# A change to a kernel

A Trainium2 kernel in raw Bass. Each change is traced through the code before it is run; then its result is given, and at the end why.

## The inputs

From the reference program:

~~~python
D_MODEL = 1024
BATCH = 1
SEQ = 256
DEPTH = 1
D_MIX = D_MODEL
HEAD_DIM = 64
RET_WIDTH = D_MIX // 2
SB_WIDTH = D_MIX - RET_WIDTH
N_RET_HEADS = RET_WIDTH // HEAD_DIM
N_SB_HEADS = SB_WIDTH // HEAD_DIM
RET_CHUNK = 128
SB_BLOCK = 128
ROPE_BASE = 10000.0
IN_COLS = 4 * RET_WIDTH + 3 * SB_WIDTH
N_KEYS = 128
N_EXPERTS = N_KEYS * N_KEYS
PEER_HEADS = 8
PEER_TOPK = 16
PEER_QDIM = 256
PEER_HALF = PEER_QDIM // 2
PEER_BLOCK = 128
EPS = 1e-6
N_ATTN_HEADS = 8
N_KV_GROUPS = 2
HEADS_PER_GROUP = N_ATTN_HEADS // N_KV_GROUPS
ATTN_WIDTH = N_ATTN_HEADS * HEAD_DIM
CONV_WIDTH = D_MODEL - ATTN_WIDTH
KV_WIDTH = N_KV_GROUPS * HEAD_DIM
N_BRANCH = 3
CMP_BLOCK = 32
CMP_STRIDE = 16
CMP_HIDDEN = 4 * HEAD_DIM
SEL_BLOCK = 64
SEL_TOPK = 16
WINDOW = 512
Q_BLOCK = 128
CONV_K = 3
D_FF = 4 * D_MODEL
IN_WIDTH = ATTN_WIDTH + 6 * KV_WIDTH + N_BRANCH * N_ATTN_HEADS + 3 * CONV_WIDTH
NEG = -1e30
FORCE_BONUS = 1e4
_drawn_inputs = setup_inputs
def setup_inputs(seed=0):
    out = dict(first_inputs(seed))
    for name, value in second_inputs(seed + 1).items():
        if name != "x":
            out[name + "_2"] = value
    return out
def setup_inputs(seed=0):
    import zlib
    import numpy as np
    out = dict(_drawn_inputs(seed))
    spreads = {}
    factors = {'g_mix_norm_2': 3.368,
     'g_q_2': 8.0,
     'g_k_2': 8.0,
     'b_cmp1_2': 8.0,
     'b_cmp2_2': 38.911,
     'g_out_2': 4.856,
     'g_ffn_norm_2': 4.425}
    for name, (base, spread) in spreads.items():
        noise = np.random.default_rng([zlib.crc32(name.encode()), seed]).standard_normal(out[name].shape)
        drawn = base * np.exp(spread * noise) if base else spread * noise
        out[name] = __import__('jax').numpy.asarray(drawn.astype(out[name].dtype))
    for name, factor in factors.items():
        out[name] = (out[name] * factor).astype(out[name].dtype)
    return out
~~~

## The kernel

This version passes the check below. Parts that the changes do not touch are left out, as marked.

~~~python
from contextlib import ExitStack
import numpy as np
import concourse.bass as bass
from concourse import mybir
ALU = mybir.AluOpType
ACT = mybir.ActivationFunctionType
AX = mybir.AxisListType
F32 = mybir.dt.float32
F32R = mybir.dt.float32r
U32 = mybir.dt.uint32
I32 = mybir.dt.int32
P = 128
NB = 2
T = NB * P
D = 1024
KC = D // P
HD = 64
NH = 8
HW = NH * HD
CHUNK = 512
SLOT = KC * CHUNK
PARTS = 4
PART = SLOT // PARTS
RING = 2
# ... lines 25 to 27 left out
NKEY = 128
NE = NKEY * NKEY
EF = CHUNK // NKEY
# ... lines 31 to 43 left out
DFF = 4096
# ... lines 45 to 54 left out
def constants():
    i = np.arange(P)
    parts = {
# ... lines 58 to 74 left out
    parts["freq"] = np.tile(np.float32(10000.0) ** (-np.arange(half, dtype=np.float32) / np.float32(half)), (P, 1))
    parts["iota"] = np.tile(np.arange(NKEY), (P, 1))
    at, out = 0, []
# ... lines 78 to 92 left out
R_Q, R_K, R_V, R_G, S_Q, S_K, S_V = range(7)
WIN = (S_Q, S_K, R_Q, R_K, S_V, R_V, R_G)
ADA_FIRST = 4
ADA_SECOND = (6, 7, 8, 9)
ADA_GATE1 = (4, 5)
ADA_GATE2 = (10, 11)
ADA = ADA_SECOND + ADA_GATE1 + ADA_GATE2
GROUPS = CHUNK // P
M_SHIFT, M_SCALE, M_SHIFT2, M_SCALE2 = 0, KC, 3 * KC, 4 * KC
G_1, G_2, G_MIX, G_OUT, G_FFN = range(5)
STREAM = (
# ... lines 104 to 111 left out
NTH = {(k, j): n for n, (k, j, _) in enumerate(STREAM)}
def emptied():
    found, count, place = {}, {"act": 0, "dve": 0}, 0
# ... lines 115 to 125 left out
EMPTIED = emptied()
# ... lines 127 to 129 left out
        self.eng, self.sem, self.n = eng, sem, 0
# ... lines 131 to 137 left out
def two_blocks(nc, a, out, stop=None):
    ctx = ExitStack()
    with ctx:
        def sb(name, shape, dt=F32):
            return ctx.enter_context(nc.sbuf_tensor(name, shape, dt))
        def sem(name):
            return ctx.enter_context(nc.semaphore(name))
# ... lines 145 to 150 left out
        pages = sb("pages", [P, 4 * D])
# ... lines 152 to 154 left out
        modc = sb("modc", [P, 5 * KC])
# ... lines 156 to 161 left out
        adab = sb("adab", [P, 6 * KC])
# ... lines 163 to 165 left out
        st = sb("st", [P, 10, 16])
# ... lines 167 to 186 left out
        ps = ctx.enter_context(nc.psum_tensor("ps", [P, 8, 512], F32))
# ... lines 188 to 195 left out
        proj = arena[:, 0:NB * 3584].rearrange("p (b n) -> p b n", b=NB)
        qT = arena[:, 7168:8192].rearrange("p (c t) -> p c t", c=4)
        kT = arena[:, 8192:9216].rearrange("p (c t) -> p c t", c=4)
        tiles = arena[:, 9216:15360].rearrange("p (k n) -> p k n", k=4)
        ada_places = [pages[:, :], arena[:, 0:4096], arena[:, 4096:8192], arena[:, 8192:12288]]
        trig = arena[:, 15360:15488].rearrange("p (f b n) -> p f b n", f=2, b=NB)
        ang = late[:, 512:576].rearrange("p (b n) -> p b n", b=NB)
        turns = late[:, 576:704].rearrange("p (f b n) -> p f b n", f=2, b=NB)
# ... lines 204 to 219 left out
        acts = [v.rearrange("p (f t) -> p f t", f=EF) for v in
# ... lines 221 to 257 left out
        pcT = spare[:, 1024:1536].rearrange("p (b g t) -> p b g t", b=NB, g=NG)
        pcs = spare[:, 1536:1792].rearrange("p (c n) -> p c n", n=CSTEP)
        cst = spare[:, 1792:1840].rearrange("p (k c) -> p k c", k=3)
        uT = arena[:, 4096:6144].rearrange("p (s f t) -> p s f t", s=2, f=4)
        ld_ident, ld_const, ld_x, ld_pos, ld_c, ld_gain, ld_early, ld_keys, ld_gates, ld_late, ld_cmp = (
# ... lines 263 to 268 stand in the diff
        split_lo = sem("split_lo")
        split_lo_pool = sem("split_lo_pool")
# ... lines 271 to 277 stand in the diff
        late_free ksum zrms zstd kv_ready kv_copied blk_ready hdn hdn_out kcmp kvar kstd kcn_ready vcmp_out kct_copied
        s_done s_max p_ready p_masked p_sum pt_done pt_out o_done o_out cs_done c_max c_exp c_ready c_tr c_out co_done co_out
        u_ready u_shifted conv_out fvar fstd relu_done u2_ready fin x_out stored choose0 choose1""".split()
        S = {n: sem(n) for n in names}
        gates_stored = [sem(f"gates_stored{k}") for k in range(2)]
        gates_landed = [sem(f"gates_landed{k}") for k in range(2)]
        block = ctx.enter_context(nc.Block())
# ... lines 285 to 294 stand in the diff
        sum_place.update({j: spare[:, D + n * CHUNK:D + (n + 1) * CHUNK] for n, j in enumerate(ADA_GATE2)})
        def summed(j):
            return list(sum_place).index(j) + 1
        def stands(eng, kind, j):
            n = NTH[kind, j]
            if kind in RAW:
                eng.wait_ge(w_used, RAW_BEFORE[n + 1])
            else:
                eng.wait_ge(parts_used, SPLIT_BEFORE[n + 1])
        def slot_left(eng, n):
            if STREAM[n][0] in RAW:
                eng.wait_ge(w_used, RAW_BEFORE[n + 1])
            elif n in BY_POOL:
                eng.wait_ge(split_lo_pool, SPLIT_BEFORE[n + 1] - POOL0)
            else:
                eng.wait_ge(split_lo, rests(SPLIT_BEFORE[n + 1]))
# ... lines 311 to 314 left out
        def part_of(kind, raw, u, cols=CHUNK):
# ... lines 316 to 319 left out
        def split_part(kind, v, u, cols=CHUNK):
# ... lines 321 to 353 left out
        @block.sync
        def _(sp):
            sp.dma_start(csilu[:, 0, :], a["c"]).then_inc(ld_c, 16)
            sp.dma_start(adab[:, :], a["ada_b"]).then_inc(ld_c, 16)
            sp.dma_start(adab_rows[:, :], a["ada_b_rows"]).then_inc(ld_c, 16)
# ... lines 359 to 375 stand in the diff
                if n >= RING:
                    slot_left(sp, n - RING)
                cols = slice(j * CHUNK, (j + 1) * CHUNK)
                if kind == "dn":
                    src, dst = a["peer_down"][j * P:(j + 1) * P, :], slot
                elif kind == "cmp":
                    src = a["w_cmp1"][j].rearrange("(m p) n -> p m n", p=P)
                    dst = slot.rearrange("p (m n) -> p m n", n=CF)
                elif kind == "down":
                    src = a["w_down"][cols, :].rearrange("(f p) n -> p f n", p=P)
                    dst = slot.rearrange("p (f n) -> p f n", n=D)
                else:
                    w = a[{"win": "w_in", "wout": "w_out", "wq": "w_query", "win2": "w_in2",
                           "wo": "w_o", "up": "w_up"}[kind]]
                    last = min((j + 1) * CHUNK, w.shape[1])
                    src = w[:, j * CHUNK:last].rearrange("(k p) n -> p k n", p=P)
# ... lines 392 to 398 stand in the diff
            sp.dma_start(const[:, hi:], a["const"][:, hi:]).then_inc(ld_const, 16)
            sp.dma_start(posi[:, :], a["positions"].rearrange("(b p) -> p b", p=P),
                         allow_slow_non_contiguous=True).then_inc(ld_pos, 16)
            sp.dma_start(spare[:, :], a["decay"]).then_inc(ld_early, 16)
            sp.dma_start(rgain, a["ret_gain"].partition_broadcast(P)).then_inc(ld_early, 16)
            for k, name in enumerate(("sb_q", "sb_k", "sb_out", "g_q")):
                sp.dma_start(small[:, k, :], a[name].partition_broadcast(P)).then_inc(ld_early, 16)
            sp.dma_start(small[:, 4:7, :].rearrange("p k d -> p (k d)"),
                         a["g_k"].partition_broadcast(P)).then_inc(ld_early, 16)
            sp.dma_start(peT[:, :, :], a["pe"]).then_inc(ld_cmp, 16)
# ... lines 409 to 421 stand in the diff
                weights(n)
            def expert_slots(i, k):
                down, up = slot_parts(i)
                if has_down(i):
                    par, _ = ring_turn(i, 0)
                    if isinstance(i, int):
                        slot_left(sp, NTH["dn", i + LEAD] - RING)
                    elif k == 0:
                        slot_left(sp, down_next - RING)
                        sp.wait_ge(split_lo, rests(down - PARTS))
                    else:
                        sp.wait_ge(split_lo, rests(down - PARTS))
# ... lines 434 to 438 left out
                sp.wait_ge(split_lo, rests(up - PARTS))
# ... lines 440 to 446 left out
            sp.wait_ge(S["late_free"], 1)
            sp.dma_start(late[:, 0:3 * HW], a["conv_w"].partition_broadcast(P)).then_inc(ld_late, 16)
            for n in range(first_late + RING, len(STREAM)):
                weights(n)
            for b in range(NB):
                sp.wait_ge(S["x_out"], b + 1)
                sp.dma_start(out[b * P:(b + 1) * P, :], x_tok[:, b, :]).then_inc(S["stored"], 16)
            sp.wait_ge(S["stored"], 16 * NB)
        @block.tensor
        def _(pe):
            def slot(n, inner):
                pe.wait_ge(w_in_slot[n % RING], 16 * (n // RING + 1))
# ... lines 459 to 476 stand in the diff
            def ada_bias(j, bank):
                pe.matmul(ps[:, bank, :], ident[0:12, j:j + 1].to_broadcast([12, P]), adab_rows[:, :],
                          start=False, stop=True).then_inc(S["ada_used"], 1)
            def ada_gate1(j, bank):
                w = ada_landed(pe, j)
                for k in range(KC):
                    pe.matmul(ps[:, bank, :], csilu[:, 1, k:k + 1].to_broadcast([P, P]), w[:, k, :],
                              start=(k == 0), stop=False)
                ada_bias(j, bank)
            def ada_gate2(j, bank):
                pe.wait_ge(S["ada_summed"], summed(j))
# ... lines 488 to 513 left out
            def row_part(u, first, last):
                hi, lo = (v[:, u, :].rearrange("p (s n) -> p s n", n=512) for v in (w_hi, w_lo))
                for b in range(NB):
                    t = slice(b * P, (b + 1) * P)
                    for half in range(2):
                        o = ps[:, 4 + 2 * b + half, :]
                        pe.matmul(o, a_hi[:, u, t], hi[:, half, :], start=first, stop=False, skip_group_check=True)
# ... lines 521 to 530 stand in the diff
                    token_part(kind, u, bank, width(kind, j))
            def by_columns(kind, j):
                n = NTH[kind, j]
                bank = free_banks(n)
                for u in range(PARTS):
                    split_landed(n, u)
                    column_part(bank, u)
            def turn_round(src, what):
# ... lines 539 to 542 left out
                mm.then_inc(S["tr_done"], 1)
            def turn_h(count, src, scale=lambda b, k: b):
                for b in range(NB):
                    pe.wait_ge(S["h_ready"], count - 1 + b)
                    for k in range(KC):
                        at = 4 * 512 + k * T + b * P
                        mm = pe.matmul(psf[:, at:at + P], src(b, k), diag[:, scale(b, k), :], start=True, stop=True)
                        if b == 1 and k % 4 == 3:
                            mm.then_inc(S["h_turned"], 1)
            def turn_x(count):
                turn_h(count, lambda b, k: x_tok[:, b, k * P:(k + 1) * P])
            def h_stands(rounds, half):
                pe.wait_ge(S["h_split"], 2 * rounds - 1 + half)
            def copied(r):
                pe.wait_ge(S["tr_copied_act"], r)
                pe.wait_ge(S["tr_copied_dve"], r)
            def head_scores(bank, b4):
                for n, (jb, ib) in enumerate(PAIRS):
                    for c in range(4):
                        lo = HD * b4
                        mm = pe.matmul(ps[:, bank + n, c * P:(c + 1) * P], kT[lo:lo + HD, c, jb * P:(jb + 1) * P],
                                       qT[lo:lo + HD, c, ib * P:(ib + 1) * P], start=True, stop=True)
                return mm
            def head_values(bank, tile, v, b4):
                for hh in range(4):
                    col = (2 * hh + b4) * HD
                    w = [tile[:, n * 512 + hh * P:n * 512 + (hh + 1) * P] for n in range(3)]
                    pe.matmul(ps[:, bank, hh * HD:(hh + 1) * HD], w[0], v[:, 0, col:col + HD], start=True, stop=True)
                    at = 4 * HD + hh * HD
                    pe.matmul(ps[:, bank, at:at + HD], w[1], v[:, 0, col:col + HD], start=True, stop=False)
                    mm = pe.matmul(ps[:, bank, at:at + HD], w[2], v[:, 1, col:col + HD], start=False, stop=True)
                return mm
            def log_stays(b4):
                ls = tiles[:, 2 * b4 + 1, :].rearrange("p (k n) -> p k n", k=3)
                pe.wait_ge(S["sb_ls"], b4 + 1)
                pe.matmul(ps[:, 4, :], con("after"), ls[:, 0, :], start=True, stop=True)
                pe.matmul(ps[:, 5, :], con("after"), ls[:, 1, :], start=True, stop=False)
                pe.matmul(ps[:, 5, :], ones, ls[:, 2, :], start=False, stop=True)
                pe.matmul(ps[:, 6, :], con("after"), ls[:, 2, :], start=True, stop=True).then_inc(S["sb_cum"], 1)
# ... lines 582 to 630 stand in the diff
                        mm = pe.transpose(psf[:, at:at + P], proj[:, b, k * P:(k + 1) * P], ident)
                mm.then_inc(S["h_turned"], 1)
            h_stands(2, 1)
            by_tokens("wout", 0)
            pe.wait_ge(S["gate_out"], 1)
            by_tokens("wout", 1)
# ... lines 637 to 639 left out
            def key_scores(j):
                pe.wait_ge(emptied_by["act"], emptied_count("wq", j))
# ... lines 642 to 650 left out
            for j in range(1, 4):
# ... lines 652 to 655 left out
                if j == 2:
                    pe.wait_ge(S["gate_out"], 2)
# ... lines 658 to 668 left out
            with pe.Fori(0, T // (2 * OB * OT)) as turn:
                for q in range(2 * OB):
                    pe.wait_ge(S["onehot_ready"], turn * (2 * OB) + (q + 1))
                    if q % 2 == 0:
                        pe.wait_ge(S["spread_out"], turn * OB + (q // 2 + 1))
# ... lines 674 to 682 left out
            def expert_products(i, k):
                down, up = slot_parts(i)
                if has_down(i):
                    pe.wait_ge(emptied_by["act"], i + (out_next - 2))
# ... lines 687 to 689 left out
                for u in range(PARTS):
                    pe.wait_ge(S["a_lo_ready"], i * PARTS + (u + 1))
# ... lines 692 to 730 left out
            def weigh(i):
                br, pt, bank = i // 2, ptile[:, i % 2, :], bank_set(i)
# ... lines 733 to 806 left out
            last = DFF // CHUNK - 1
            for j in range(last + 2):
                if j <= last:
                    by_columns("up", j)
                if j >= 1:
                    for u in range(PARTS):
                        pe.wait_ge(S["a_lo_ready"], (STEPS + j - 1) * PARTS + u + 1)
# ... lines 814 to 816 left out
        def _(act):
            own = Chain(act, act_own)
            def squares(b0, width, view, row):
                for b in range(NB):
                    act.activation(view(b)[1], view(b)[0], ACT.Square,
                                   accum_out=st[:, row, b0 + b:b0 + b + 1]).then_inc(S["sumsq"], 1)
            def add_squares(j, wait, count, junk):
                act.wait_ge(S[wait], count)
                cols = slice(j * CHUNK, (j + 1) * CHUNK)
                for b in range(NB):
                    act.activation(junk[:, b, 0:CHUNK], x_tok[:, b, cols], ACT.Square,
                                   accum_out=st[:, 0, NB * j + b:NB * j + b + 1]).then_inc(S["sumsq"], 1)
            def root(cols, src, dst, wait, count, done):
                act.wait_ge(S[wait], count)
                rows = (cols + 15) // 16
# ... lines 832 to 841 stand in the diff
                        act.copy(a_hi[:, u, :], acts[:, u, :]).then_inc(S["a_hi_ready"], 1)
                    if SPLIT_BEFORE[n]:
                        act.wait_ge(parts_used, SPLIT_BEFORE[n] + u + 1 - PARTS)
                    act.copy(split_part(kind, w_hi, u, width(kind, j)),
                             part_of(kind, wring[:, n % RING, :], u, width(kind, j))).then_inc(split_hi, 1)
            def h_round(r, order=(0, 1), gain=None, full=0):
                for n, half in enumerate(order):
                    cols = slice(half * 4, half * 4 + 4)
                    if full:
                        act.wait_ge(S["h_scaled"], full - 1 + n)
                        ins = act.copy(hT_hi[:, cols, :], h_full[:, cols, :])
                    else:
                        act.wait_ge(S["h_turned"], 2 * r - 1 + n)
# ... lines 855 to 862 left out
            def copy_round(r, dst):
                act.wait_ge(S["tr_done"], r)
                act.copy(dst, psf[:, 4 * 512:6 * 512]).then_inc(S["tr_copied_act"], 1)
            def empty(kind, j, dst, src, func=ACT.Copy, bias=0.0):
                stands(act, kind, j)
                act.activation(dst, src, func, bias=bias).then_inc(emptied_by["act"], 1)
            act.wait_ge(ld_c, 48)
            act.activation(csilu[:, 1, :], csilu[:, 0, :], ACT.Silu).then_inc(S["silu_c"], 1)
            act.wait_ge(ld_x, 16)
            squares(0, D, lambda b: (x_tok[:, b, :], h_tok[:, b, :]), 0)
            root(NB, 1, 2, "var", 1, "std")
            h_round(1, full=2)
            split("win", S_Q)
            def take_win(j):
                empty("win", j, proj[:, :, j * HW:(j + 1) * HW], ps[:, 0:2, :])
            def log_break(b4):
                t = tiles[:, 2 * b4, :]
                act.wait_ge(S["sb_z"], b4 + 1)
                own(act.activation(t, psf[:, 4 * 512:7 * 512], ACT.Abs))
                own(act.activation(t, t, ACT.Exp, scale=-1.0))
                act.activation(t, t, ACT.Ln, bias=1.0).then_inc(S["sb_L"], 1)
            def weight_exp(b4):
                t = tiles[:, 2 * b4, :]
                act.wait_ge(S["sb_logw"], b4 + 1)
# ... lines 887 to 889 left out
            act.wait_ge(S["angles"], 1)
            act.activation(trig[:, :, :, :], turns, ACT.Sin).then_inc(S["trig_ready"], 1)
# ... lines 892 to 896 left out
            copy_round(1, qT.rearrange("p c t -> p (c t)"))
            log_break(0)
            split("win", S_V)
            take_win(R_K)
            weight_exp(0)
            log_break(1)
# ... lines 903 to 912 stand in the diff
            act.activation(proj[:, :, 3 * HW:4 * HW], proj[:, :, 3 * HW:4 * HW], ACT.Silu).then_inc(S["ret_gate"], 1)
            act.wait_ge(S["ada_used"], ADA_FIRST + ADA.index(ADA_GATE1[-1]) + 1)
            act.copy(GATE1, psf[:, 0:D]).then_inc(S["gate_out"], 1)
            root(16, 4, 6, "var_s", 3, "std_s")
            h_round(2, (1, 0))
            split("wout", 1)
# ... lines 919 to 924 left out
            def take_scores(j):
                bank = 4 + 2 * (j % 2)
# ... lines 927 to 929 left out
            for j in range(4):
                split(*(("wq", j + 1) if j < 3 else ("dn", 0)))
                b0 = pair("wq", j)
                empty("wq", j, qryT[:, 4 * j:4 * j + 4, :].rearrange("p c t -> p (c t)"),
                      psf[:, b0 * 512:b0 * 512 + 1024])
                if j == 1:
                    act.wait_ge(S["ada_used"], ADA_FIRST + len(ADA))
                    act.copy(GATE2, psf[:, 6 * 512:6 * 512 + D]).then_inc(S["gate_out"], 1)
                if j >= 1:
                    take_scores(j - 1)
            def down_gelu(k):
                b0 = 2 * ((EMPTIED[down0][0] + k) % 2)
                act.activation(acts[k % LEAD].rearrange("p f t -> p (f t)"), psf[:, b0 * 512:b0 * 512 + 1024],
                               ACT.Gelu).then_inc(emptied_by["act"], 1)
# ... lines 944 to 963 left out
            with act.Fori(0, T // (4 * TT)) as turn:
                for q in range(4):
                    group, e, u = turn * 4 + q, q % 2, q // 2
                    if e == 0:
                        act.wait_ge(gates_stored[u], turn * 16 + 16)
                    act.wait_ge(S["onehot_used"], turn * 8 + (OB + 2 * q + 2))
# ... lines 970 to 976 left out
            def expert_split(i, k, up, parts, last_up=None):
                par, landed = ring_turn(i, up)
                act.wait_ge(w_in_slot[par], landed)
                for u in range(PARTS):
                    if last_up is not None:
                        act.wait_ge(parts_used, last_up + (u + 1))
                        act.copy(a_hi[:, u, :], acts[k][:, u, :]).then_inc(S["a_hi_ready"], 1)
                    act.wait_ge(parts_used, parts + (u + 1 - PARTS))
# ... lines 985 to 1008 left out
            def take_win2(j):
                b0, n = pair("win2", j), width("win2", j)
# ... lines 1011 to 1064 left out
            act.copy(kcmpT[:, :], ps[:, 7, 256:320]).then_inc(S["kct_copied"], 1)
# ... lines 1066 to 1072 left out
            act.copy(pcT.rearrange("p b g t -> p (b g t)"), ps[:, 4, :]).then_inc(S["c_out"], 1)
            act.wait_ge(S["conv_out"], 1)
            act.wait_ge(S["o_out"], 5)
            for b in range(NB):
                act.activation(tmp[:, b, :], h_tok[:, b, 0:HW], ACT.Square, accum_out=st[:, 0, b:b + 1])
                act.activation(sh1[:, b, :], z[:, b, Z_H:Z_H + HW], ACT.Square, accum_out=st[:, 0, 2 + b:3 + b])\
                    .then_inc(S["sumsq"], 1)
# ... lines 1080 to 1089 left out
            for j in range(DFF // CHUNK + 1):
# ... lines 1091 to 1095 left out
                if j < DFF // CHUNK:
                    b0 = pair("up", j)
                    if j >= 2:
                        act.wait_ge(S["a_lo_ready"], (STEPS + j - 1) * PARTS)
                    empty("up", j, uT[:, j % 2, :, :].rearrange("p f t -> p (f t)"),
                          psf[:, b0 * 512:b0 * 512 + 1024], ACT.Relu)
# ... lines 1102 to 1107 stand in the diff
                src = proj[:, b, 0:2 * HW].rearrange("p (h f d) -> p h f d", f=2, d=HD // 2)
                dst = h_tok[:, b, :].rearrange("p (h f d) -> p h f d", f=2, d=HD // 2)
                sin, cos = (trig[:, f, b, :].unsqueeze(1).to_broadcast([P, 2 * NH, HD // 2]) for f in range(2))
                own(pool.tensor_tensor(dst[:, :, 0, :], src[:, :, 0, :], cos, ALU.mult))
                own(pool.tensor_tensor(rot[0], src[:, :, 1, :], sin, ALU.mult))
                own(pool.tensor_tensor(dst[:, :, 0, :], dst[:, :, 0, :], rot[0], ALU.subtract))
# ... lines 1114 to 1119 stand in the diff
                    hi, lo = (split_part(STREAM[n][0], v, u) for v in (w_hi, w_lo))
                    pool.tensor_tensor(lo, part_of(STREAM[n][0], wring[:, n % RING, :], u), hi, ALU.subtract)\
                        .then_inc(split_lo_pool, 1)
            with pool.Fori(0, T // (2 * OB * OT)) as turn:
                for q in range(2 * OB):
                    e = q % OB
                    pool.wait_ge(S["onehot_raw"], turn * (2 * OB) + (q + 1))
# ... lines 1127 to 1133 left out
            pool.wait_ge(S["h_turned"], 8)
            own(pool.memset(sh1[0:1, 0, :], 0.0))
            own(pool.memset(sh2[0:2, 0, :], 0.0))
            pool.wait_ge(emptied_by["act"], emptied_count("win2", 4))
            u = z[:, :, Z_H:Z_H + HW]
            pool.tensor_tensor(u, z[:, :, Z_C:Z_C + HW], u, ALU.mult).then_inc(S["u_ready"], 1)
# ... lines 1140 to 1145 left out
            pool.wait_ge(emptied_by["act"], emptied_count("win2", 5))
# ... lines 1147 to 1153 left out
            pool.tensor_tensor(u, u, z[:, :, Z_B:Z_B + HW], ALU.mult).then_inc(S["conv_out"], 1)
        @block.vector
        def _(dve):
            own = Chain(dve, dve_own)
            def rstd(turn, n, width):
                dve.tensor_scalar(st[:, 1, 0:n], st[:, 0, 0:n], 1.0 / width, EPS, ALU.mult, ALU.add)\
                    .then_inc(S["var"], 1)
                dve.wait_ge(S["std"], turn)
                own(dve.reciprocal(st[:, 3, 0:n], st[:, 2, 0:n]))
            def copy_round(r, dst):
                dve.wait_ge(S["tr_done"], r)
                dve.tensor_copy(dst, psf[:, 6 * 512:8 * 512]).then_inc(S["tr_copied_dve"], 1)
            def split(kind, j, acts=None, step=None, parts=range(PARTS)):
                n = NTH[kind, j]
                for u in parts:
                    if acts is not None:
                        act_rest(acts, u, step)
                    dve.wait_ge(split_hi, SPLIT_BEFORE[n] + u + 1)
                    hi, lo = (split_part(kind, v, u, width(kind, j)) for v in (w_hi, w_lo))
                    dve.tensor_tensor(lo, part_of(kind, wring[:, n % RING, :], u, width(kind, j)), hi, ALU.subtract)\
                        .then_inc(split_lo, 1)
            def h_round(r, order=(0, 1), gain=None, shift=None):
                if shift is not None:
                    for half in range(2):
                        dve.wait_ge(S["h_turned"], 2 * r - 1 + half)
# ... lines 1179 to 1181 left out
                        ins.then_inc(S["h_scaled"], 1)
                for n, half in enumerate(order):
                    cols = slice(half * 4, half * 4 + 4)
# ... lines 1185 to 1195 left out
                    ins.then_inc(S["h_split"], 1)
            def over_heads(row, n=NH):
                v = st[:, row, 0:NB * n].rearrange("p (b h) -> p b h", b=NB)
                return v.unsqueeze(3).to_broadcast([P, NB, n, HD])
            def head_gain(k, n=NH):
                return small[:, k, :].unsqueeze(1).unsqueeze(1).to_broadcast([P, NB, n, HD])
# ... lines 1202 to 1204 left out
            def scales(turn, n, width, sums, halves=False):
                dve.wait_ge(S["sumsq"], sums)
                if halves:
                    own(dve.tensor_tensor(st[:, 0, 0:n], st[:, 0, 0:n], st[:, 0, n:2 * n], ALU.add))
                rstd(turn, n, width)
                for b in range(NB):
                    for k in range(b, n, NB):
                        ins = dve.tensor_scalar(diag[:, k, :], ident, st[:, 3, k:k + 1], None, ALU.mult)
# ... lines 1213 to 1222 stand in the diff
                dve.wait_ge(S["mod_ready"], turn)
            def sum_rows(j):
                if j in ADA_SECOND[1:]:
                    dve.wait_ge(S["ada_used"], ADA_FIRST + ADA_SECOND.index(j))
                w, s = ada_landed(dve, j), csilu[:, 1, :]
                own(dve.tensor_scalar(w[:, 0, :], w[:, 0, :], s[:, 0:1], None, ALU.mult))
                for k in range(1, KC):
                    ins = dve.scalar_tensor_tensor(w[:, 0, :] if k < KC - 1 else sum_place[j], w[:, k, :], s[:, k:k + 1],
                                                   w[:, 0, :], ALU.mult, ALU.add)
                    if k < KC - 1:
                        own(ins)
                ins.then_inc(S["ada_summed"], 1)
            dve.wait_ge(S["silu_c"], 1)
            for j in range(ADA_FIRST):
# ... lines 1237 to 1243 stand in the diff
            dve.wait_ge(ld_const, 16)
            own(dve.tensor_copy(posf[:, :], posi[:, :]))
            for b in range(NB):
                own(dve.tensor_scalar(ang[:, b, :], con("freq"), posf[:, b:b + 1], None, ALU.mult))
            for f, quarter in enumerate((0.0, 0.25)):
                t = turns[:, f, :, :]
# ... lines 1250 to 1260 left out
            ins.then_inc(S["angles"], 1)
            def sb_norms():
                dve.wait_ge(S["std_s"], 1)
                own(dve.reciprocal(st[:, 8:10, :], st[:, 6:8, :]))
                for k, v in enumerate((sq_, sk_)):
                    own(dve.tensor_tensor(v, v, over_heads(8 + k), ALU.mult))
                    dve.tensor_tensor(v, v, head_gain(k), ALU.mult).then_inc(S["sbq_ready"], 1)
            def sb_logs(b4):
                t = [tiles[:, 2 * b4 + k, :] for k in range(2)]
                zed = psf[:, 4 * 512:7 * 512]
                dve.wait_ge(S["sb_L"], b4 + 1)
# ... lines 1272 to 1278 left out
            def sb_weights(b4):
                t = tiles[:, 2 * b4, :]
                dve.wait_ge(S["sb_cum"], b4 + 1)
                dve.tensor_tensor(t, t, psf[:, 4 * 512:7 * 512], ALU.add).then_inc(S["sb_logw"], 1)
            def sb_mask(b4):
                t = tiles[:, 2 * b4, :]
                mask = con("before").unsqueeze(1).to_broadcast([P, 4, P])
                dve.wait_ge(S["sb_exp"], b4 + 1)
# ... lines 1287 to 1293 left out
            dve.wait_ge(emptied_by["act"], emptied_count("win", S_Q))
# ... lines 1295 to 1300 left out
            dve.wait_ge(emptied_by["act"], emptied_count("win", S_K))
            head_sums(5, sk_, flat)
            dve.tensor_scalar(st[:, 4:6, :], st[:, 4:6, :], 1.0 / HD, EPS, ALU.mult, ALU.add).then_inc(S["var_s"], 1)
# ... lines 1304 to 1308 left out
            split("win", S_V)
            sb_weights(0)
            sb_mask(0)
            sum_rows(8)
            sb_logs(1)
# ... lines 1314 to 1321 stand in the diff
            for b4 in range(2):
# ... lines 1323 to 1360 stand in the diff
            dve.wait_ge(S["ret_gate"], 1)
            yw = proj[:, :, 0:HW]
            own(dve.tensor_tensor(yw, yw, rgain.unsqueeze(1).to_broadcast([P, NB, HW]), ALU.mult))
            dve.tensor_tensor(yw, yw, proj[:, :, 3 * HW:4 * HW], ALU.mult).then_inc(S["y_ready"], 1)
            h_round(2, (1, 0))
            split("wout", 1)
            dve.wait_ge(S["gate_out"], 1)
            for j in range(2):
# ... lines 1369 to 1371 left out
                b0, cols = pair("wout", j), slice(j * CHUNK, (j + 1) * CHUNK)
# ... lines 1373 to 1377 left out
                dve.sem_inc(emptied_by["dve"], 1)
# ... lines 1379 to 1405 left out
            with dve.Fori(0, PH // 2) as turn:
                dve.wait_ge(S["sub_out"], turn + 1)
# ... lines 1408 to 1525 left out
            for v in range(2):
                for hi in range(2):
                    win = kvA[:, v, :, :].rearrange("p g (n m two) -> p two m g n", two=2, m=8)
# ... lines 1529 to 1646 left out
            for j in range(2):
                if j == 1:
                    split("up", 0, parts=range(PARTS - 1))
                b0, cols = pair("wo", j), slice(j * CHUNK, (j + 1) * CHUNK)
# ... lines 1651 to 1719 left out
~~~

## The check

Each version is built for the chip and then run in the instruction-level simulator with its race detector on. The run must end, and the outputs must be finite and agree with the reference within bounds. A version can fail by a data race, a semaphore race, a deadlock, NaN or inf, wrong values, a read of memory that it has not written, or a refusal by the build. The simulator fills memory that was never written with NaN and refuses most reads of bytes that still belong to an earlier tile.

## Change 1, to the kernel above

~~~diff
--- before.py
+++ after.py
@@ -263,6 +263,7 @@
             sem(s) for s in ("ld_ident", "ld_const", "ld_x", "ld_pos", "ld_c", "ld_gain", "ld_early", "ld_keys", "ld_gates",
                              "ld_late", "ld_cmp"))
         ada_in = [sem(f"ada_in{k}") for k in range(ADA_FIRST)]
+        ada_later_in = sem("ada_later_in")
         w_in_slot = [sem(f"w_in_slot{k}") for k in range(RING)]
         w_used = sem("w_used")
         split_hi = sem("split_hi")
@@ -271,7 +272,7 @@
         parts_used = sem("parts_used")
         emptied_by = {"act": sem("emptied_by_act"), "dve": sem("emptied_by_dve")}
         dve_own, act_own, pool_own = sem("dve_own"), sem("act_own"), sem("pool_own")
-        names = """silu_c h_scaled ada_summed ada_used mod_ready gate_out sumsq var std h_ready h_turned h_split tr_done tr_copied_act tr_copied_dve angles trig_ready
+        names = """silu_c h_scaled ada_summed ada_used mod_taken mod_ready gate_out sumsq var std h_ready h_turned h_split tr_done tr_copied_act tr_copied_dve angles trig_ready
         rot_ready ret_scores ret_decayed ret_y ret_y_out ret_gate var_s std_s sbq_ready sb_z sb_abs sb_exp sb_L sb_ls sb_cum
         sb_logw sb_w sb_y sb_y_out y_ready x1_ready qry_ready sub_done sub_out
         tr_hi a_hi_ready a_lo_ready score_max exp_done sel_ready sel_turned cur_ready onehot_raw onehot_ready onehot_used spread_out weighed x2_ready
@@ -285,10 +286,15 @@
         def emptied_count(kind, j):
             return EMPTIED[NTH[kind, j]][2]
         def pair(kind, j):
-            return 0 if kind == "win" else 2 * (EMPTIED[NTH[kind, j]][0] % 2)
+            return 2 * (EMPTIED[NTH[kind, j]][0] % 2)
+        def ada_rows(j):
+            return a["ada_w"][:, j * CHUNK:(j + 1) * CHUNK].rearrange("(k p) n -> p k n", p=P)
         def ada_landed(eng, j):
             first = j < ADA_FIRST
-            eng.wait_ge(ada_in[j if first else 0], 16 if first else 16 * (ADA.index(j) + 2))
+            if first:
+                eng.wait_ge(ada_in[j], 16)
+            else:
+                eng.wait_ge(ada_later_in, 16 * (ADA.index(j) + 1))
             return ada_places[j if first else 0].rearrange("p (k n) -> p k n", n=CHUNK)
         sum_place = {j: ada_places[j][:, 0:CHUNK] for j in range(ADA_FIRST)}
         sum_place.update({j: ada_sum for j in ADA_SECOND})
@@ -359,17 +365,6 @@
             hi = CONST["ones"][1]
             sp.dma_start(const[:, 0:hi], a["const"][:, 0:hi]).then_inc(ld_ident, 16)
             sp.dma_start(x_tok[:, :, :], a["x"].rearrange("(b p) n -> p b n", p=P)).then_inc(ld_x, 16)
-            def ada_weights(j):
-                first = j < ADA_FIRST
-                if not first:
-                    n = ADA.index(j)
-                    if n and ADA[n - 1] in sum_place:
-                        sp.wait_ge(S["ada_summed"], summed(ADA[n - 1]))
-                    else:
-                        sp.wait_ge(S["ada_used"], ADA_FIRST + n if n else 1)
-                sp.dma_start(ada_places[j if first else 0].rearrange("p (k n) -> p k n", k=KC),
-                             a["ada_w"][:, j * CHUNK:(j + 1) * CHUNK].rearrange("(k p) n -> p k n", p=P))\
-                    .then_inc(ada_in[j if first else 0], 16)
             def weights(n):
                 kind, j, _ = STREAM[n]
                 slot = wring[:, n % RING, :]
@@ -392,7 +387,7 @@
                     dst = slot.rearrange("p (k n) -> p k n", k=KC)[:, :, 0:last - j * CHUNK]
                 sp.dma_start(dst, src).then_inc(w_in_slot[n % RING], 16)
             for j in range(ADA_FIRST):
-                ada_weights(j)
+                sp.dma_start(ada_places[j].rearrange("p (k n) -> p k n", k=KC), ada_rows(j)).then_inc(ada_in[j], 16)
             sp.dma_start(gains[:, :, :], a["gains"]).then_inc(ld_gain, 16)
             for n in range(RING):
                 weights(n)
@@ -409,13 +404,8 @@
             sp.dma_start(cbias[:, :, :], a["b_cmp1"]).then_inc(ld_cmp, 16)
             sp.dma_start(w2[:, :, :, :], a["w_cmp2"].rearrange("v (f p) d -> p v f d", p=P)).then_inc(ld_cmp, 16)
             sp.dma_start(b2[:, :, :], a["b_cmp2"]).then_inc(ld_cmp, 16)
-            turns = {RING + n: j for n, j in enumerate(ADA[0:5])}
-            turns.update({NTH["wout", 1] + 1: 5, NTH["wq", 0] + 1: 10, NTH["wq", 1] + 1: 11})
-            for n in range(RING, NTH["wq", RING] + 1):
-                if n in turns:
-                    ada_weights(turns[n])
-                if n < NTH["wq", RING]:
-                    weights(n)
+            for n in range(RING, NTH["wq", RING]):
+                weights(n)
             sp.wait_ge(S["h_ready"], 4)
             sp.dma_start(keys.rearrange("p c n -> p (c n)"), a["keys"]).then_inc(ld_keys, 16)
             for n in range(NTH["wq", RING], down_next):
@@ -459,18 +449,14 @@
                 return wring[:, n % RING, :].rearrange("p (k n) -> p k n", n=inner)
             def free_banks(n):
                 place = EMPTIED[n][0]
-                if STREAM[n][0] == "win":
-                    if place:
-                        pe.wait_ge(emptied_by["act"], place)
-                    return 0
                 if place >= 2:
                     who, count = BY_PLACE[place - 2]
                     pe.wait_ge(emptied_by[who], count)
                 return 2 * (place % 2)
-            def ada_columns(j):
+            def ada_columns(j, bank):
                 pe.wait_ge(S["ada_summed"], summed(j))
                 for g in range(GROUPS):
-                    at = 3 * 512 + GROUPS * j + g
+                    at = bank * 512 + GROUPS * j + g
                     mm = pe.matmul(psf[:, at:at + 1], sum_place[j][:, g * P:(g + 1) * P], ones[:, 0:1],
                                    start=True, stop=True)
                 mm.then_inc(S["ada_used"], 1)
@@ -521,10 +507,10 @@
                         pe.matmul(o, a_hi[:, u, t], lo[:, half, :], start=False, stop=False, skip_group_check=True)
                         mm = pe.matmul(o, a_lo[:, u, t], hi[:, half, :], start=False, stop=last, skip_group_check=True)
                 mm.then_inc(parts_used, 1)
-            def by_tokens(kind, j, rounds=None):
+            def by_tokens(kind, j, rounds=None, parts=range(PARTS)):
                 n = NTH[kind, j]
                 bank = free_banks(n)
-                for u in range(PARTS):
+                for u in parts:
                     if rounds and u % 2 == 0:
                         h_stands(rounds, u // 2)
                     split_landed(n, u)
@@ -582,49 +568,54 @@
             pe.wait_ge(ld_ident, 16)
             turn_x(2)
             for j in range(ADA_FIRST):
-                ada_columns(j)
+                ada_columns(j, 3)
             by_tokens("win", S_Q, 1)
             by_tokens("win", S_K)
             by_tokens("win", R_Q)
             pe.wait_ge(S["sbq_ready"], 2)
             turn_round(lambda k, b: proj[:, b, (4 * HW + k * P):(4 * HW + (k + 1) * P)], KC)
-            ada_columns(6)
+            ada_columns(6, 7)
             copied(1)
             head_scores(4, 0).then_inc(S["sb_z"], 1)
             by_tokens("win", R_K)
             pe.wait_ge(ld_const, 16)
             log_stays(0)
-            ada_columns(7)
+            ada_columns(7, 7)
             pe.wait_ge(S["sb_logw"], 1)
             head_scores(4, 1).then_inc(S["sb_z"], 1)
             by_tokens("win", S_V)
             log_stays(1)
-            ada_columns(8)
-            by_tokens("win", R_V)
+            ada_columns(8, 7)
+            by_tokens("win", R_V, parts=range(0, 2))
+            pe.wait_ge(emptied_by["act"], emptied_count("win", S_V))
             for b4 in range(2):
                 pe.wait_ge(S["sb_w"], b4 + 1)
-                head_values((7, 2)[b4], tiles[:, 2 * b4, :], proj[:, :, 6 * HW:7 * HW], b4).then_inc(S["sb_y"], 1)
+                head_values(b4, tiles[:, 2 * b4, :], proj[:, :, 6 * HW:7 * HW], b4).then_inc(S["sb_y"], 1)
             pe.wait_ge(S["rot_ready"], 2)
             pe.wait_ge(S["sb_logw"], 2)
-            pe.wait_ge(S["sb_y_out"], 2)
+            pe.wait_ge(S["mod_taken"], 1)
             turn_round(lambda k, b: h_tok[:, b, k * P:(k + 1) * P], KC)
-            by_tokens("win", R_G)
+            by_tokens("win", R_V, parts=range(2, PARTS))
             copied(2)
             head_scores(4, 0).then_inc(S["ret_scores"], 1)
-            ada_columns(9)
+            pe.wait_ge(S["sb_y_out"], 2)
+            by_tokens("win", R_G, parts=range(0, 2))
+            pe.wait_ge(S["ret_decayed"], 1)
+            head_scores(4, 1).then_inc(S["ret_scores"], 1)
+            by_tokens("win", R_G, parts=range(2, PARTS))
+            ada_columns(9, 7)
+            pe.wait_ge(emptied_by["act"], emptied_count("win", R_V))
+            for b4 in range(2):
+                pe.wait_ge(S["ret_decayed"], b4 + 1)
+                head_values(2 + b4, tiles[:, b4, :], proj[:, :, 2 * HW:3 * HW], b4).then_inc(S["ret_y"], 1)
             pe.wait_ge(ld_c, 48)
             pe.wait_ge(emptied_by["act"], emptied_count("win", R_G))
             ada_gate1(4, 0)
-            pe.wait_ge(S["ret_decayed"], 1)
-            head_scores(4, 1).then_inc(S["ret_scores"], 1)
-            head_values(7, tiles[:, 0, :], proj[:, :, 2 * HW:3 * HW], 0).then_inc(S["ret_y"], 1)
-            pe.wait_ge(S["ret_decayed"], 2)
-            head_values(2, tiles[:, 1, :], proj[:, :, 2 * HW:3 * HW], 1).then_inc(S["ret_y"], 1)
             ada_gate1(5, 1)
             for half in (1, 0):
                 pe.wait_ge(S["y_ready"], 2 - half)
                 if half == 1:
-                    pe.wait_ge(S["ret_y_out"], 2)
+                    pe.wait_ge(S["mod_ready"], 2)
                 for k in range(4 * half, 4 * half + 4):
                     for b in range(NB):
                         at = 4 * 512 + k * T + b * P
@@ -832,10 +823,10 @@
                 cols = min(cols, 16)
                 act.activation(st[:, dst:dst + rows, 0:cols], st[:, src:src + rows, 0:cols], ACT.Sqrt)\
                     .then_inc(S[done], 1)
-            def split(kind, j, acts=None, last=None):
+            def split(kind, j, acts=None, last=None, parts=range(PARTS)):
                 n = NTH[kind, j]
                 act.wait_ge(w_in_slot[n % RING], 16 * (n // RING + 1))
-                for u in range(PARTS):
+                for u in parts:
                     if acts is not None:
                         if last is not None:
                             act.wait_ge(parts_used, SPLIT_BEFORE[last] + u + 1)
@@ -903,10 +894,11 @@
             split("win", R_V)
             take_win(S_V)
             weight_exp(1)
-            split("win", R_G)
+            split("win", R_G, parts=range(0, 2))
+            copy_round(2, qT.rearrange("p c t -> p (c t)"))
+            split("win", R_G, parts=range(2, PARTS))
             take_win(R_V)
             root(16, 5, 7, "var_s", 2, "std_s")
-            copy_round(2, qT.rearrange("p c t -> p (c t)"))
             split("wout", 0)
             take_win(R_G)
             act.wait_ge(emptied_by["act"], emptied_count("win", R_G))
@@ -1102,6 +1094,15 @@
         @block.gpsimd
         def _(pool):
             own = Chain(pool, pool_own)
+            def ada_weights(j):
+                n = ADA.index(j)
+                if n and ADA[n - 1] in sum_place:
+                    pool.wait_ge(S["ada_summed"], summed(ADA[n - 1]))
+                else:
+                    pool.wait_ge(S["ada_used"], ADA_FIRST + n if n else 1)
+                pool.dma_start(pages[:, :].rearrange("p (k n) -> p k n", k=KC), ada_rows(j)).then_inc(ada_later_in, 16)
+            for j in ADA[0:3]:
+                ada_weights(j)
             pool.wait_ge(S["trig_ready"], 1)
             pool.wait_ge(emptied_by["act"], emptied_count("win", R_K))
             for b in range(NB):
@@ -1114,6 +1115,8 @@
                 own(pool.tensor_tensor(dst[:, :, 1, :], src[:, :, 1, :], cos, ALU.mult))
                 own(pool.tensor_tensor(rot[1], src[:, :, 0, :], sin, ALU.mult))
                 pool.tensor_tensor(dst[:, :, 1, :], dst[:, :, 1, :], rot[1], ALU.add).then_inc(S["rot_ready"], 1)
+            for j in ADA[3:]:
+                ada_weights(j)
             for n in BY_POOL:
                 for u in range(PARTS):
                     pool.wait_ge(split_hi, SPLIT_BEFORE[n] + u + 1)
@@ -1213,10 +1216,11 @@
                     ins.then_inc(S["h_ready"], 1)
             dve.wait_ge(ld_ident, 16)
             scales(1, NB, D, 2)
-            def modulation(turn, used, first, scale, which):
-                cols = slice(first, first + 2 * KC)
+            def take_columns(slots, used, bank):
+                cols = slice(GROUPS * slots[0], GROUPS * (slots[-1] + 1))
                 dve.wait_ge(S["ada_used"], used)
-                own(dve.tensor_tensor(modc[:, cols], ps[:, 3, cols], adab[:, cols], ALU.add))
+                return dve.tensor_tensor(modc[:, cols], ps[:, bank, cols], adab[:, cols], ALU.add)
+            def modulation(turn, scale, which):
                 cols = slice(scale, scale + KC)
                 dve.scalar_tensor_tensor(modc[:, cols], modc[:, cols], 1.0, gains[:, which, :], ALU.add, ALU.mult)\
                     .then_inc(S["mod_ready"], 1)
@@ -1237,7 +1241,8 @@
                 sum_rows(j)
             dve.wait_ge(ld_c, 48)
             dve.wait_ge(ld_gain, 16)
-            modulation(1, ADA_FIRST, M_SHIFT, M_SCALE, G_1)
+            own(take_columns(range(ADA_FIRST), ADA_FIRST, 3))
+            modulation(1, M_SCALE, G_1)
             h_round(1, gain=column(modc, M_SCALE), shift=column(modc, M_SHIFT))
             split("win", S_Q)
             dve.wait_ge(ld_pos, 16)
@@ -1314,8 +1319,9 @@
             split("win", R_V)
             sb_weights(1)
             sb_mask(1)
+            take_columns(ADA_SECOND[0:3], ADA_FIRST + 3, 7).then_inc(S["mod_taken"], 1)
             sum_rows(9)
-            split("win", R_G)
+            split("win", R_G, parts=range(0, 2))
             ys, yr = heads(proj[:, :, HW:2 * HW]), heads(proj[:, :, 0:HW])
             sqr = tiles[:, 3, 0:1024].rearrange("p (b h d) -> p b h d", b=NB, d=HD)
             dve.wait_ge(S["rot_ready"], 2)
@@ -1323,38 +1329,43 @@
                 dve.wait_ge(S["sb_y"], b4 + 1)
                 for b in range(NB):
                     ins = dve.tensor_copy(every_other(proj[:, b, HW:2 * HW], b4),
-                                          ps[:, (7, 2)[b4], b * 256:(b + 1) * 256].rearrange("p (h d) -> p h d", d=HD))
+                                          ps[:, b4, b * 256:(b + 1) * 256].rearrange("p (h d) -> p h d", d=HD))
                 ins.then_inc(S["sb_y_out"], 1)
+            copy_round(2, kT.rearrange("p c t -> p (c t)"))
+            split("win", R_G, parts=range(2, PARTS))
             dve.wait_ge(S["sb_y_out"], 2)
             head_sums(5, ys, sqr)
             dve.tensor_scalar(st[:, 5, :], st[:, 5, :], 1.0 / HD, EPS, ALU.mult, ALU.add).then_inc(S["var_s"], 1)
-            copy_round(2, kT.rearrange("p c t -> p (c t)"))
-            dve.wait_ge(S["std_s"], 2)
-            own(dve.reciprocal(st[:, 9, :], st[:, 7, :]))
-            own(dve.tensor_tensor(ys, ys, over_heads(9), ALU.mult))
-            dve.tensor_tensor(ys, ys, head_gain(2), ALU.mult).then_inc(S["y_ready"], 1)
-            split("wout", 0)
-            for b4 in range(2):
+            def ret_decay(b4):
                 dve.wait_ge(S["ret_scores"], b4 + 1)
                 for n in range(3):
                     ins = dve.tensor_tensor(tiles[:, b4, n * 512:(n + 1) * 512].rearrange("p (h i) -> p h i", h=4),
                                             ps[:, 4 + n, :].rearrange("p (h i) -> p h i", h=4),
                                             decay[:, n % 2, b4::2, :], ALU.mult)
                 ins.then_inc(S["ret_decayed"], 1)
+            ret_decay(0)
+            dve.wait_ge(S["std_s"], 2)
+            own(dve.reciprocal(st[:, 9, :], st[:, 7, :]))
+            own(dve.tensor_tensor(ys, ys, over_heads(9), ALU.mult))
+            dve.tensor_tensor(ys, ys, head_gain(2), ALU.mult).then_inc(S["y_ready"], 1)
+            split("wout", 0, parts=range(0, 2))
+            ret_decay(1)
+            split("wout", 0, parts=range(2, PARTS))
             for b4 in range(2):
                 dve.wait_ge(S["ret_y"], b4 + 1)
                 for b in range(NB):
                     ins = dve.tensor_copy(every_other(proj[:, b, 0:HW], b4),
-                                          ps[:, (7, 2)[b4], b * 256:(b + 1) * 256].rearrange("p (h d) -> p h d", d=HD))
+                                          ps[:, 2 + b4, b * 256:(b + 1) * 256].rearrange("p (h d) -> p h d", d=HD))
                 ins.then_inc(S["ret_y_out"], 1)
             dve.wait_ge(S["ret_y_out"], 2)
             ysum = st[:, 4, :].rearrange("p (b h) -> p b h", b=NB)
             own(dve.tensor_reduce(ysum, yr, AX.X, ALU.add))
             own(dve.tensor_scalar(st[:, 4, :], st[:, 4, :], 1.0 / HD, None, ALU.mult))
             own(dve.tensor_tensor(yr, yr, over_heads(4), ALU.subtract))
-            modulation(2, ADA_FIRST + len(ADA_SECOND), M_SHIFT2, M_SCALE2, G_2)
             head_sums(4, yr, sqr)
             dve.tensor_scalar(st[:, 4, :], st[:, 4, :], 1.0 / HD, EPS, ALU.mult, ALU.add).then_inc(S["var_s"], 1)
+            own(take_columns(ADA_SECOND[3:], ADA_FIRST + len(ADA_SECOND), 7))
+            modulation(2, M_SCALE2, G_2)
             dve.wait_ge(S["std_s"], 3)
             own(dve.reciprocal(st[:, 8, :], st[:, 6, :]))
             own(dve.tensor_tensor(yr, yr, over_heads(8), ALU.mult))
~~~

### Trace

1. The diff in order.
 - New semaphores `ada_later_in` and `mod_taken`.
 - `pair` drops its "win" case. `ada_landed` waits on `ada_later_in` for j >= 4.
 - SP loses the later ada loads and their `turns` table. First loads stay on `ada_in[j]`.
 - `free_banks` drops its "win" case. `ada_columns` takes a bank.
 - `by_tokens` gains `parts`.
 - PE order: ada columns 0-3 go to bank 3 and 6-9 to bank 7. Stick-breaking values go to banks 0/1, retention values to banks 2/3. R_V and R_G are split in halves.
 - ACT: `split` gains `parts`, and `copy_round(2, ...)` moves between the R_G halves.
 - Pool: DMAs of the later ada chunks into `pages`.
 - DVE: `take_columns` and `modulation` are separated. The value copies read banks `b4` and `2 + b4`, and the decay steps move.

2. Semaphore counts for the later ada chunks. `ADA` is (6,7,8,9,4,5,10,11). Chunk 6 waits for 16, chunk 7 for 32, chunk 11 for 128, which is `16 * (ADA.index(j) + 1)`. Do two DMAs in flight share this semaphore, which the Trainium skill's DMA page warns about? Chunk 7 is issued only after `ada_summed` for chunk 6, and that sum comes after the wait for 16. Chunk 4 (n=4, previous chunk 9) also waits on a sum. Chunk 5 (n=5) waits for `ada_used` >= 9, after PE used chunk 4. Only one is ever in flight. Chunk 6 waits for `ada_used` >= 1, so PE has consumed the sum of chunk 0 held in `pages[:, 0:512]`. This closes.

3. Is the Pool DMA legal? Source and destination are both F32, with no cast, and the target is SBUF. `for j in ADA[0:3]` comes before rotation, and its last wait is the sum of chunk 7. DVE's wait for `rot_ready` comes after `sum_rows(9)`, and `sum_rows(9)` needs chunk 9. Chunk 9 is in `for j in ADA[3:]`, after rotation on Pool. Rotation waits for `trig_ready` and R_K emptied, neither of which needs chunk 9. No cycle closes there.

4. Which banks do the "win" products use now? `free_banks` returns `2 * (place % 2)`. Places follow `WIN`: S_Q 0, S_K 1, R_Q 2, R_K 3, S_V 4, R_V 5, R_G 6. The passing code's `emptied_by["act"] >= place` wait fits this numbering. So:
 - S_Q -> banks 0,1
 - S_K -> banks 2,3
 - R_Q -> banks 0,1
 - R_K -> banks 2,3
 - S_V -> banks 0,1
 - R_V -> banks 2,3
 - R_G -> banks 0,1

 Bank 3 held the ada columns 0-15. DVE takes them before `h_round(1, ...)`, whose split gates S_Q, so S_K cannot overtake that read.

5. Who reads those products? The only emptying line for "win" is `empty("win", j, proj[:, :, j * HW:(j + 1) * HW], ps[:, 0:2, :])` in `take_win`. It stands between the hunks and is not altered. It does not call `pair`. For S_K, R_K and R_V it therefore reads banks 0 and 1 while the product stands in 2 and 3. Before the change `free_banks` returned 0 for every "win" chunk, so the two agreed. Now they do not.

6. Does the misread also race? Take R_K, where the lines are printed.
 - ACT runs `split("win", S_V)`, `take_win(R_K)`, `weight_exp(0)`. The read of banks 0,1 waits only for `parts_used` through R_K (16).
 - After R_K, PE runs `log_stays(0)`, `ada_columns(7, 7)`, `pe.wait_ge(S["sb_logw"], 1)`, `head_scores(4, 1)` and `by_tokens("win", S_V)`, whose output is banks 0,1.
 - Its bank wait is for place 4: `BY_PLACE[2]`, the emptying of R_Q (count 3). The count that ACT's R_K read gives is 4, so it is not covered.

7. Could another wait order S_V's writes after that read? The S_V split's high part is issued before `take_win(R_K)` on ACT. DVE's `split("win", S_V)` waits on `split_hi` alone. `sb_logw` 1 comes from DVE's `sb_weights(0)` after `sb_cum` 1, with ACT's `weight_exp(0)` downstream of it. The chunk-7 sum waits for its DMA and for chunk 6's use. None of the printed waits ahead of S_V's writes on PE includes `emptied_by["act"]` >= 4. PE may write banks 0,1 while ACT reads them. The Trainium skill's PSUM page says a TensorE write beside a ScalarE read in one bank and quadrant raises a collision, and that the hardware does not arbitrate.

8. Other odd chunks. For S_K, ACT's read of banks 0,1 waits for 8 parts, while R_Q's first matmul into banks 0,1 waits for place 0 to be emptied. The DVE place of R_Q's split is left out, so the S_K pair is likely but not shown. For R_V, ACT waits for 24 parts and reads banks 0,1. PE writes R_G parts 0 and 1 there after `sb_y_out` 2 and the emptying of S_V. ACT's read of R_V comes after `split("win", R_G, parts=range(2, PARTS))`. The last two R_G parts also come with no wait on R_V's emptying, since `pe.wait_ge(emptied_by["act"], emptied_count("win", R_V))` stands only after them. That is a second printed race.

9. Values, if the races were ignored. The S_K columns of `proj` would get S_Q's product or part of R_Q's. R_V would get stick-breaking values or R_G partial sums. These are finite but wrong. The banks were written earlier, so no unwritten read arises.

10. Bank 7. Does `ada_columns(6, 7)`, issued before `copied(1)`, overwrite the turned keys at columns 24-27? `turn_round` fills banks 4-7 and DVE copies banks 6,7. The order holds if `sum_rows(6)` follows DVE's first `copy_round`. Those DVE lines are left out, so this stays undecided. Chunks 7 and 8 follow `copied(1)`. `mod_taken` is waited on before the second turn, and chunk 9 follows `copied(2)`. These close.

11. Retention values. Banks 2,3 are written after R_V's emptying and after PE's own R_V matmuls. Bank 2 and 3 reads by DVE wait for `ret_y`. For `wout` 0 (place 7, banks 2,3), PE waits for `mod_ready` 2, which DVE raises after its `ret_y_out` copies. This closes.

12. Weighing. The certain fault is the unmoved `ps[:, 0:2, :]` in `take_win` against alternating PE banks. It gives unordered ACT reads and PE writes of banks 0,1, shown with printed lines for R_K/S_V and R_V/R_G. It also gives wrong projections. The race is met in the middle of the run, while values are compared only at the end. The forecast is a data race in PSUM, with wrong values second.

Verdict before the run: it fails with a data race (chance of passing: 4 in 100).

### Result

The version failed with a data race.

~~~text
PsumBankConflict: PSUM bank conflict (core 0): PE WRITE(ps) and the earlier Activation READ(ps) both use PSUM bank 0, partitions 0-31, and nothing orders them: the earlier instruction is Activation instruction #21 and engine PE is only synchronized with Activation instructions through #17.
Prior Instruction I-6542 : ACT Activation wait:S[parts_used]>=8 out=[dt.float32@arena_set+2560:[[16384, 128], [3584, 2], [1, 512]]] in=[dt.float32@ps_set:[[4096, 128], [1, 1024]], 0, 1, 0] func=ActivationFunctionType.Copy  update:S[emptied_by_act]++1
Current Instruction I-558 :  PE Matmult wait:S[split_lo]>=9 out=[dt.float32@ps_set:[[4096, 128], [1, 512]]] in=[dt.float32r@w_hi_set:[[4096, 128], [1, 512]], dt.float32r@hT_hi_set:[[2048, 128], [1, 128]]] start_tensor_calc=True stop_tensor_calc=False tile_size=(128, 128) tile_position=(0, 0) 
~~~

## Trying a fix

Step 5 found it; step 8's likely pair reports first. Offset 2560 with `parts_used` 8 is S_K, read from bank 0; `split_lo` 9 is R_Q's first part. `take_win` needs `pair`'s bank. Step 10's chunk 6 must likewise wait for `copied(1)` before it writes bank 7.

~~~diff
--- before.py
+++ after.py
@@ -575,6 +575,6 @@
             pe.wait_ge(S["sbq_ready"], 2)
             turn_round(lambda k, b: proj[:, b, (4 * HW + k * P):(4 * HW + (k + 1) * P)], KC)
+            copied(1)
             ada_columns(6, 7)
-            copied(1)
             head_scores(4, 0).then_inc(S["sb_z"], 1)
             by_tokens("win", R_K)
@@ -866,5 +866,6 @@
             split("win", S_Q)
             def take_win(j):
-                empty("win", j, proj[:, :, j * HW:(j + 1) * HW], ps[:, 0:2, :])
+                b0 = pair("win", j)
+                empty("win", j, proj[:, :, j * HW:(j + 1) * HW], ps[:, b0:b0 + 2, :])
             def log_break(b4):
                 t = tiles[:, 2 * b4, :]
~~~

ACT now reads the banks that `free_banks` gave PE, and the wait two places back orders the reuse. `copied(1)` keeps chunk 6 off bank 7 until both copies end. That move could deadlock only if DVE's left-out `sum_rows(7)` stood before its first `copy_round`, an order which the unmoved line could not bear either. The main risk left is a hidden race in left-out lines. Chance of passing: 83 in 100.

The patched version passed the check.

The pass confirms that reader and producer now share a bank pair and that the two-place wait covers the reuse. That cures the fault at its source; it was not run on a chip. Step 10 left that order undecided, so the need for the second hunk rests on left-out lines. No run tested it alone.

## Why change 1 failed

The consumer must read the producer's banks, and that read must be ordered before the next write to them by another engine. Before the change every "win" product stood in banks 0,1 and PE waited `emptied_by["act"]` >= place, which protected the same read line.

A chip would be harmed. By the code, `S_K` takes the wrong product in any order, and the Trainium skill's PSUM page says a TensorE write overlapping a ScalarE read of one bank and quadrant raises an error and mostly corrupts the read.

The trace in hindsight. Step 5 decided it.

The message settles step 8's open doubt: the `S_K`/`R_Q` pair, called "likely but not shown" there because the place of `R_Q`'s split is left out, is the pair reported. The pairs `R_K`/`S_V` (steps 6 and 7) and `R_V`/`R_G` (step 8) have the same cause; no run shows them.

Step 10 left open whether `ada_columns(6, 7)` writes columns 24-27 of bank 7 before DVE has copied the turned keys, since the DVE lines are left out. Neither run settles that. The patched version puts `copied(1)` first, so it does not have this risk.

To carry over. When PSUM products move from one fixed bank pair to alternating pairs and the producer's wait is loosened to two places back, check that every reader, including helpers outside the diff, reads the banks in which its product now stands, and that the loosened wait, or another one, still orders the next write to them after that read.
